# A change to a kernel

A Trainium2 kernel in raw Bass. Each change is traced through the code before it is run; then its result is given, and at the end why.

## The inputs

From the reference program:

~~~python
D_MODEL = 1024
BATCH = 1
SEQ = 256
DEPTH = 2
HEAD_DIM = 64
DIL_PAIRS = ((128, 1), (512, 4), (2048, 16))
N_DIL_GROUPS = len(DIL_PAIRS)
DIL_HEADS_PER_GROUP = 4
DIL_HEADS = N_DIL_GROUPS * DIL_HEADS_PER_GROUP
SB_HEADS = 4
DIL_WIDTH = DIL_HEADS * HEAD_DIM
SB_WIDTH = SB_HEADS * HEAD_DIM
DIL_OUT_WIDTH = DIL_HEADS_PER_GROUP * HEAD_DIM
N_BRANCHES = 2
IN_COLS = 3 * DIL_WIDTH + 3 * SB_WIDTH + N_BRANCHES * D_MODEL
D_FF = 2816
CONV_WIDTH = 3
ROPE_THETA = 500000.0
ROPE_DIM = HEAD_DIM // 4
Q_BLOCK = 128
NORM_EPS = 1e-5
MAX_POS_OFFSET = 4096
MASK_VALUE = -1e30
CHUNK = 64
N_MEM = 256
EPS = 1e-6
NEG_INF = -1e30
H_A = 8
DH_A = 64
D_LAT = 128
H_IDX = 8
DH_IDX = 64
TOPK_MAX = 256
H_B = 4
DH_B = 64
H_C = 16
H_C_KV = 2
G_C = H_C // H_C_KV
DH_C = 64
WINDOW = 128
WIN_CHUNKS = WINDOW // CHUNK
BAND = (WIN_CHUNKS + 1) * CHUNK
H_X = 4
DH_X = 64
D_FF_2 = 4 * D_MODEL
N_BUCKETS = 32
MAX_DIST = 1024
H_BIAS = H_A + H_B + H_C
N_EVEN = (DEPTH + 1) // 2
N_ODD = DEPTH // 2
def setup_inputs(seed=0):
    out = dict(first_inputs(seed))
    for name, value in second_inputs(seed + 1).items():
        if name != "x":
            out[name + "_2"] = value
    return out
def setup_inputs(seed=0):
    import zlib
    import numpy as np
    out = dict(_drawn_inputs(seed))
    spreads = {}
    factors = {'od_sinks_2': 8.0}
    for name, (base, spread) in spreads.items():
        noise = np.random.default_rng([zlib.crc32(name.encode()), seed]).standard_normal(out[name].shape)
        drawn = base * np.exp(spread * noise) if base else spread * noise
        out[name] = __import__('jax').numpy.asarray(drawn.astype(out[name].dtype))
    for name, factor in factors.items():
        out[name] = (out[name] * factor).astype(out[name].dtype)
    return out
~~~

## The kernel

This version passes the check below. Parts that the changes do not touch are left out, as marked.

~~~python
from contextlib import ExitStack
import concourse.bass as bass
import numpy as np
from concourse import mybir
F32 = mybir.dt.float32
F32R = mybir.dt.float32r
BF16 = mybir.dt.bfloat16
I32 = mybir.dt.int32
ALU = mybir.AluOpType
ACT = mybir.ActivationFunctionType
AX = mybir.AxisListType
P = 128
TT = 2
SEQ = TT * P
D = 1024
KD = D // P
DEPTH = 2
HD = 64
DIL = (1, 4, 16)
DIL_WINDOW = (128, 512, 2048)
NG, HG = 3, 4
QKV1 = 3072
GC = 256
NGC = 2 * D // GC
FF1 = 2816
FB = 256
NFB = FF1 // FB
FF2 = 4096
MB = 256
NMB = FF2 // MB
EV_COLS = 2760
OD_COLS = 1280
HA, HB, HC, HX = 8, 4, 16, 4
TOPK = 64
IN2_ORDER = ((1, 2, 0, 3, 4, 5), (0, 2, 1))
EVEN_GROUPS = {9: [("qi", 0), ("qi", 1)], 10: [("ki",), ("uk",)], 11: [("idx", 0, 0), ("idx", 0, 1)], 12: [("idx", 0, 2), ("idx", 0, 3)],
               13: [("ck",), ("qkb", 0)], 14: [("idx", 1, 0), ("qa", 0)], 15: [("idx", 1, 1), ("qa", 1)], 16: [("idx", 1, 2)],
               17: [("idx", 1, 3), ("qkb", 1)], 18: [("qkb", 2), ("ka", 0)], 19: [("ka", 1), ("va", 0)], 20: [("va", 1)], 99: [("qkb", 3)]}
ODD_GROUPS = {5: [("qk2", 0)], 6: [("qk2", 1)], 9: [("qk2", 4)], 99: [("qk2", 2), ("qk2", 3)]}
O2_GROUPS = (2, 3, 0, 1), (0, 1, 2, 3)
O2_CHUNKS = (KD // 2, 0), (0, KD // 2)
NBUCKET = 32
NBIAS = HA + HB + HC
ODD_NORMS = (23, 26)
# ... lines 45 to 52 stand in the diff
PB_AT = 1
WIDE_LAG, PAIR_LAG = 2, 2
BIG = 1e30
SENTINEL = -3e38
SCALE = HD ** -0.5
EPS1, EPS2 = 1e-5, 1e-6
LAM_INIT = 0.8 - 0.6
TWO_PI = 2.0 * np.pi
PI_HI, PI_MID = 6.28125, float(np.float32(TWO_PI - 6.28125))
PI_LO = float(np.float32(TWO_PI - 6.28125 - np.float64(np.float32(TWO_PI - 6.28125))))
ROUND = 12582912.0
CH = 2048
RAW = 3
HALF = CH // 2
HL = 4
C_ID, C_ONE, C_TRI, C_SBM, C_ADM, C_HOT, C_INV = 0, 128, 256, 384, 768, 1024, 1536
C_COLS = 1544
M_COLS = 3 * P + 3 * SEQ
BAND_SKEW = 16
BAND_LOADS = P // BAND_SKEW
BAND_W = 512
PITCH = 512
def shape_constants():
    c = np.zeros((P, C_COLS), np.float32)
    i = np.arange(P)
    c[:, C_ID:C_ID + P] = np.eye(P)
    c[:, C_ONE:C_ONE + P] = 1.0
    c[:, C_TRI:C_TRI + P] = i[:, None] >= i[None, :]
    q = np.arange(SEQ)
    c[:, C_SBM:C_SBM + SEQ] = BIG * (i[:, None] >= q[None, :])
    c[:, C_SBM + SEQ:C_SBM + SEQ + P] = BIG * (i[:, None] >= i[None, :])
    c[:64, C_ADM + 192:C_ADM + 256] = -BIG
    r = np.arange(383)
# ... lines 86 to 94 left out
    for qt in range(TT):
# ... lines 96 to 125 left out
def build_network(nc, a, out):
# ... lines 127 to 171 left out
    for l in range(DEPTH):
        even = l % 2 == 0
# ... lines 174 to 178 left out
        w, cols = (a["ev_w_in_2"][0], EV_COLS) if even else (a["od_w_in_2"][0], OD_COLS)
        for j in IN2_ORDER[l % 2]:
            plan.job(("in2", l, j), wide(w, 512 * j, min(512, cols - 512 * j)))
        for keys in (EVEN_GROUPS if even else ODD_GROUPS).values():
# ... lines 183 to 186 left out
        w = a["ev_w_out_2"][0] if even else a["od_w_out_2"][0]
# ... lines 188 to 229 left out
    with ExitStack() as ctx:
# ... lines 231 to 243 left out
        proj = sb("proj", [P, TT, QKV1])
# ... lines 245 to 247 left out
        o_nat = sb("o_nat", [P, TT, D])
# ... lines 249 to 261 left out
        ps = ctx.enter_context(nc.psum_tensor("ps", [P, 8, 512], F32))
# ... lines 263 to 287 left out
        gain_rows = o_nat[0:GAIN_ROWS - 2, 0, :]
# ... lines 289 to 319 left out
        pe_out = sem("pe_out")
# ... lines 321 to 323 left out
        ev_act = sem("ev_act")
# ... lines 325 to 391 left out
        sink_exp = sem("sink_exp")
        block = ctx.enter_context(nc.Block())
        def yb(tt, c):
            return 2 * tt + c % 2
        def in2_banks(l, p):
            late = (((4, (6, 2)), (5, (7, 3))), ((1, (1, 6)), (2, (7, 3))))[l % 2]
            return dict(late).get(p, (yb(0, p), yb(1, p)))
        def yxb(tt, c):
            return ((2, 3), (0, 1))[tt][c]
        def y2b(tt, c):
            return 6 * c + tt
        def unit(qt, slot, w, parts, bias, pv, o_bank, o_col, sel_mask=None):
            return dict(qt=qt, slot=slot, w=w, parts=parts, bias=bias, pv=pv, o_bank=o_bank, o_col=o_col, sel=sel_mask)
        def half(i):
            return 64 * (i % 2)
        def dilated_units():
            us = []
            for qt in range(TT):
                nk = P * (qt + 1)
                for h in range(HG):
                    parts, pv = [], []
                    for g in range(NG):
                        i = g * HG + h
                        b = half(i)
                        parts.append((g * nk, nk, qT[b:b + 64, i // 2, qt * P:qt * P + P], qT[b:b + 64, 6 + i // 2, 0:nk]))
                        pv += [proj[:, s, 1536 + i * HD:1536 + i * HD + HD] for s in range(qt + 1)]
                    at = (0, 3 * P)[qt]
                    us.append(unit(qt, h, 3 * nk, parts, dil_mask[:, at:at + 3 * nk], pv, 6, (qt * HG + h) * HD))
            return us
        def head_unit(qt, q, k, nk_of, bias, v, slot, o, masked):
            nk = nk_of(qt)
            return unit(qt, slot, nk, [(0, nk, q(qt), k(nk))], bias(qt, nk), [v(s) for s in range(nk // P)], *o(qt),
# ... lines 424 to 429 stand in the diff
            return lambda qt, nk: band[:, h, SEQ - nk:SEQ]
        def even_heads():
            hs = []
            for i in range(2 * HB):
# ... lines 434 to 440 stand in the diff
            for i in range(HA):
# ... lines 442 to 448 stand in the diff
            for i in range(HC):
                b, kv = half(i), i // 8
                hs.append((lambda qt, i=i, b=b: qT[b:b + 64, i // 2, qt * P:qt * P + P],
                           lambda nk, kv=kv, b=b: qT[b:b + 64, 8 + kv, 0:nk], causal, band_of(i),
                           lambda s, kv=kv: proj[:, s, 1152 + HD * kv:1152 + HD * kv + HD], i, out_at(HD * i), False))
            return hs
        def cross_heads():
            hs = []
            for i in range(HX):
                b = half(i)
                hs.append((lambda qt, i=i, b=b: qT[b:b + 64, i // 2, qt * P:qt * P + P],
                           lambda nk, i=i, b=b: qT[b:b + 64, 2 + i // 2, 0:nk], lambda qt: SEQ, lambda qt, nk: None,
                           lambda s, i=i: kvn[:, s, 256 + HD * i:256 + HD * i + HD], i, lambda qt, i=i: (6 + qt, HD * i), False))
            return hs
        stages = []
        for l in range(DEPTH):
            stages.append((("dil", l), dilated_units()))
        for l in range(DEPTH):
            if l % 2 == 0:
                heads = even_heads() + dsa_heads()
            else:
                heads = odd_heads()
            us = [head_unit(qt, *h) for j in range(0, len(heads), 2) for qt in range(TT) for h in heads[j:j + 2]]
            stages.append((("even" if l % 2 == 0 else "odd", l), us))
            stages.append((("cross", l), [head_unit(qt, *h) for qt in range(TT) for h in cross_heads()]))
        first_unit, n_units = {}, 0
        units_of = {}
        for k, us in stages:
            for d in us:
                d["wide"] = us[-1]["w"] > SEQ
                d["deep"] = k[0] == "cross"
                d["joint"] = k[0] == "even" and d["slot"] < 2 * HB
# ... lines 481 to 484 left out
        for k, us in stages:
            for i, d in enumerate(us):
                if d["wide"]:
                    eng = ("dve", "act")[i % 2]
                elif k[0] == "even":
# ... lines 490 to 494 left out
        n_joint = 2 * HB * TT // 2
# ... lines 496 to 499 left out
        for key in [k for l in range(DEPTH) for k in (("mix", l), ("ffn", l))] + [("final", 0)] + \
# ... lines 501 to 507 left out
        def wait_product(eng, key, tt, c=1):
            if c == 0 and key in by_columns:
                eng.wait_ge(cols_out, TT * by_columns.index(key) + tt + 1)
# ... lines 511 to 531 left out
        def evs_act2(l, what, j=0):
# ... lines 533 to 536 left out
            place = IN2_ORDER[l % 2].index(j) if what == "in2" else 0
# ... lines 538 to 558 left out
        def scores_of(u, d):
            if d["wide"]:
                return ps[:, 2 * (u % 2):2 * (u % 2) + 2, :].rearrange("p b n -> p (b n)")[:, 0:d["w"]]
            if d["deep"]:
                return ps[:, u % 4, 0:d["w"]]
            return ps[:, u % 2, 0:d["w"]]
        def scores_pair(u):
            return ps[:, u % 4:u % 4 + 2, 0:SEQ]
        def turned(u, d):
            if d["wide"]:
                return ps[:, 4:6, :].rearrange("p b n -> p (b n)")[:, 0:d["w"]]
            at = d["w"] * (u % 2)
            return ps[:, 4 + u // 2 % 2, at:at + d["w"]]
        def pair_width(d):
            return d["w"] if d["joint"] else 2 * d["w"]
        def turned_pair(u, d):
            return ps[:, 4 + u // 2 % 2, 0:pair_width(d)]
        def values_of(u, d, pair=False):
            if d["wide"]:
                at = 3072 + 768 * (u % 2)
                return work[:, at:at + d["w"]]
            at = 3072 + 512 * (u // 2 % 3)
            if pair:
                return work[:, at:at + pair_width(d)]
            at += d["w"] * (u % 2)
            return work[:, at:at + d["w"]]
        def bank_of(key):
            if key[0] == "qk2" and key[2] in (2, 3):
                return {2: 7, 3: 3}[key[2]]
            if key[0] == "qkx" and key[2] == 2:
                return 5
            if key[0] == "ox":
                return key[2]
# ... lines 592 to 598 stand in the diff
        def group_ready(eng, key):
            eng.wait_ge(pe_grp, plan.groups[key] + 1)
        @block.sync
        def _(sp):
            sp.dma_start(ident, a["cst"][:, C_ID:C_ID + P]).then_inc(ident_in, 16)
            x_src = a["x"][0].rearrange("(t p) d -> p t d", p=P)
            first = plan.chunks[0][2][0][2]
            kh, h = KD // 4, HALF
            sp.dma_start(x[:, :, 0:512], x_src[:, :, 0:512]).then_inc(x_in, 16)
            sp.dma_start(raw[:, 0, 0:h].rearrange("p (k n) -> p k n", k=kh), first[:, 0:kh, :]).then_inc(first_half_in, 16)
            sp.dma_start(x[:, :, 512:D], x_src[:, :, 512:D]).then_inc(x_rest_in, 16)
            sp.dma_start(raw[:, 0, h:CH].rearrange("p (k n) -> p k n", k=kh), first[:, kh:2 * kh, :]).then_inc(landed[0], 16)
            for n in range(1, NCH):
                kc, cols, srcs = plan.chunks[n]
                if n == RAW:
                    sp.dma_start(cst[:, P:], a["cst"][:, P:]).then_inc(cst_in, 16)
                    sp.dma_start(conv_rows[0:6, :], a["conv_w"].rearrange("l i d -> (l i) d")).then_inc(rows_in, 16)
                    sp.dma_start(conv_rows[6:8, :], a["conv_b"]).then_inc(rows_in, 16)
                    sp.dma_start(work[0:NBUCKET, 3840:3840 + NBIAS], a["rel_bias_table_2"]).then_inc(rows_in, 16)
                    sp.dma_start(gain_rows[0:2, :], a["norm_ffn"]).then_inc(rows_in, 16)
                    sp.dma_start(gain_rows[2:14, :], a["norm_g_2"].rearrange("l i d -> (l i) d")).then_inc(rows_in, 16)
                    sp.dma_start(gain_rows[14:16, :], a["xa_mem_norm_2"]).then_inc(rows_in, 16)
                    sp.dma_start(gain_rows[16:17, :], a["norm_final"].unsqueeze(0)).then_inc(rows_in, 16)
                    sp.dma_start(pos_i[:], a["positions"].rearrange("a (t p) -> p (a t)", p=P),
                                 allow_slow_non_contiguous=True).then_inc(pos_in, 16)
                if n >= RAW:
                    sp.wait_ge(hi_done, 2 * (n - RAW + 1))
                    sp.wait_ge(lo_done, 2 * (n - RAW + 1))
                dst = raw[:, n % RAW, 0:kc * cols].rearrange("p (k n) -> p k n", k=kc)
                for c0, w, src in srcs:
                    sp.dma_start(dst[:, :, c0:c0 + w], src).then_inc(landed[n % RAW], 16)
            out_dst = out[0].rearrange("(t p) d -> p t d", p=P)
            for c in range(2):
# ... lines 632 to 635 left out
        def _(pool):
# ... lines 637 to 658 left out
            for l in range(DEPTH):
# ... lines 660 to 670 left out
                if l == DEPTH - 1:
                    pool.wait_ge(pe_grp, plan.groups["mix", l, 3] + 1)
                    pool.dma_start(o_nat[:], a["mem_2"][0].rearrange("(t p) d -> p t d", p=P)).then_inc(mem_in, 16)
# ... lines 674 to 676 left out
                for b in range(NFB):
# ... lines 678 to 682 left out
                    if l == DEPTH - 1 and 1 <= b <= BAND_LOADS:
                        pool.wait_ge(ulo, g)
                        band_load(0, HA + HB, b - 1)
# ... lines 686 to 700 left out
            for l in range(DEPTH):
# ... lines 702 to 705 left out
                if l % 2 == 0:
                    root(("ckv", l), 2)
                    parts = [[o_nat[:, qt, c0:c0 + 512].rearrange("p (h d) -> p h d", d=P) for c0 in (512, 0)] for qt in range(TT)]
# ... lines 709 to 712 left out
                    total, r = small[:, 2:2 + TT, 0:HB], small[:, 4:4 + TT, 0:HB]
                    nc.gpsimd.tensor_tensor(r, total, small[:, 0, 0:TT * HB].rearrange("p (t h) -> p t h", t=TT), ALU.pow).then_inc(diff_step, 1)
                    pool.wait_ge(diff_step, l // 2 + 1)
                    for qt, (o, t) in enumerate(parts):
                        nc.gpsimd.tensor_tensor(o, o, r[:, qt].unsqueeze(2).to_broadcast([P, HB, P]), ALU.mult).then_inc(diff_ready, 1)
                for k, key in enumerate(("y2", "yx", "ym")):
                    if key == "ym" and l + 1 < DEPTH:
                        pool.dma_start(o_nat[:], a["mem_2"][0].rearrange("(t p) d -> p t d", p=P)).then_inc(mem_in, 16)
                        for i in range(BAND_LOADS):
                            pool.wait_ge(m_lo, NMB * l + i + 4)
                            band_load(HA + HB, HC, i)
# ... lines 724 to 735 left out
        def _(pe):
# ... lines 737 to 851 left out
            def spare(n, bank):
                for _ in range(n):
                    nc.tensor.matmul(ps[:, bank, :], ident_b[:], ident_b[:].unsqueeze(1).to_broadcast([P, 4, P]), start=True, stop=True)
            def stream(tag, l, src, ready, gs=(0, 1, 2, 3), spares=(0, 0, 0), ahead=2):
                turned, waited = [0], [0]
                def turn_to(i):
                    while turned[0] <= min(i, 3):
                        t = turned[0]
                        if t == 0 and spares[0]:
                            spare(spares[0], spares[2])
# ... lines 862 to 866 left out
                def need(i):
                    while waited[0] <= i:
                        turn_to(waited[0] + ahead - 1)
                        if waited[0] == 0 and spares[1]:
                            spare(spares[1], spares[2])
                        pe.wait_ge(grp_dve, plan.by_number[plan.groups[tag, l, gs[waited[0]]]][2])
                        waited[0] += 1
                return dict(turn_to=turn_to, need=need, place=gs.index, ahead=ahead)
# ... lines 875 to 957 left out
            def memory_stream(l):
                return stream("mem", l, o_nat, lambda h: pe.wait_ge(mem_in, 16 * (l + 1)))
# ... lines 960 to 962 left out
            spare(2, 0)
# ... lines 964 to 983 left out
            for l in range(DEPTH):
                def turn_qk(g):
                    c0 = 2 * P * g if g < 6 else 2304 + 2 * P * (g - 6)
                    turn_blocks(("qk1", l, g), [proj[:, tt, c0 + b * P:c0 + (b + 1) * P] for b in range(2) for tt in range(TT)])
# ... lines 988 to 1027 left out
                for h in range(HG):
                    pe.wait_ge(sb_att, HG * l + h + 1)
                    att = sba(h)
                    v = [proj[:, s, 2816 + h * HD:2816 + (h + 1) * HD] for s in range(TT)]
                    nc.tensor.matmul(ps[:, 6, h * HD:(h + 1) * HD], att[:, 0:P], v[0], start=True, stop=True)
                    at = (HG + h) * HD
                    nc.tensor.matmul(ps[:, 6, at:at + HD], att[:, P:SEQ], v[0], start=True, stop=False)
                    nc.tensor.matmul(ps[:, 6, at:at + HD], att[:, SEQ:384], v[1], start=False, stop=True).then_inc(sb_o, 1)
                def turn_branch(g):
                    c0 = 512 * ("a", "b").index(g)
                    turn_blocks(("y1", l, g), [o_nat[:, tt, c0 + b * P:c0 + (b + 1) * P] for b in range(2) for tt in range(TT)])
# ... lines 1039 to 1060 left out
                sm = stream("mix", l, o_nat, lambda h: pe.wait_ge(mixed, 4 * l + 2 * h + 2), ahead=1)
# ... lines 1062 to 1094 left out
            for l in range(DEPTH):
                even = l % 2 == 0
# ... lines 1097 to 1100 left out
                cols = EV_COLS if even else OD_COLS
                order = IN2_ORDER[l % 2]
                def blocks_of(c0):
                    return [proj[:, tt, c0 + b * P:c0 + (b + 1) * P] for b in range(2) for tt in range(TT)]
                def taken(*k):
                    pe.wait_ge(grp_act, plan.by_number[plan.groups[(k[0], l) + k[1:]]][1])
                def even_group(k):
# ... lines 1108 to 1114 left out
                    elif k[0] == "ck":
                        pe.wait_ge(c_ready, 2)
                        turn_blocks(key, [proj[:, tt, 512:640] for tt in range(TT)])
# ... lines 1118 to 1142 left out
                            mm = nc.tensor.matmul(bank[:, b * SEQ:(b + 1) * SEQ], ukT[:, 2 * k[1] + b, :], kicT[:, 1, :], start=True, stop=True)
                        mm.then_inc(pe_grp, 1)
                    else:
                        bank = group_bank(key)
                        nc.tensor.matmul(bank, kicT[:, 1, k[1] * P:k[1] * P + P], uv, start=True, stop=True).then_inc(pe_grp, 1)
                def odd_group(k):
                    g = k[1]
                    if g < 4:
                        pe.wait_ge(ev_act, evs_act2(l, "in2", g // 2))
                        turn_blocks(("qk2", l, g), blocks_of(2 * P * g))
                    else:
                        pe.wait_ge(kdup_ready, 2)
                        turn_blocks(("qk2", l, g), [kdup2(tt, kv) for kv in range(2) for tt in range(TT)])
                def groups_at(s):
                    for k in (EVEN_GROUPS if even else ODD_GROUPS).get(s, ()):
                        (even_group if even else odd_group)(k)
                def in2_half(p, h):
                    j = order[p]
                    banks = in2_banks(l, p)
                    c, half_of = divmod(h, 2)
                    n = min(512, cols - 512 * j)
                    half_chunk(plan.jobs["in2", l, j][c], half_of, mhi, mlo, c * (KD // 2), [[(0, n, banks[tt])] for tt in range(TT)],
                               c == 0, c == 1, sx if p == 0 else None)
                last = len(order) - 1
                for s in range(4 * last + (0 if even else 2)):
                    p, h = divmod(s, 4)
                    if h == 0 and p >= 2:
                        pe.wait_ge(ev_act, evs_act2(l, "in2", order[p - 2]))
                    groups_at(s)
                    in2_half(p, h)
                if even:
                    groups_at(4 * last)
# ... lines 1175 to 1187 stand in the diff
                        if i in EVEN_TURNS:
                            so["turn_to"](EVEN_TURNS.index(i))
                    so = stream("o2", l, o_nat, lambda h: pe.wait_ge(o_ready, o_counts["dsa", l]) if h else pe.wait_ge(diff_ready, TT * (l // 2 + 1)),
                                O2_GROUPS[0])
                    attention(("even", l), even_waits)
                else:
                    so = stream("o2", l, o_nat, lambda h: pe.wait_ge(o_ready, o_counts[("odd a", "odd b")[h], l]), O2_GROUPS[1])
                    pe.wait_ge(grp_dve, plan.by_number[plan.groups["qk2", l, 4]][2])
                    taken("qk2", 1)
                    def odd_waits(i):
                        if i in (0, 2):
                            in2_half(last, 2 + i // 2)
                        if i == 8:
                            groups_at(99)
                        if i + 1 == HC:
                            pe.wait_ge(grp_dve, plan.by_number[plan.groups["qk2", l, 2]][2])
                            taken("qk2", 3)
                        if i in ODD_TURNS:
                            so["turn_to"](ODD_TURNS.index(i))
                    attention(("odd", l), odd_waits)
                wide_job(("out2", l, 0), mhi, mlo, [y2b(0, 0), y2b(1, 0)], stream=so, ks=O2_CHUNKS[l % 2])
                wide_job(("out2", l, 1), mhi, mlo, [y2b(0, 1), y2b(1, 1)], ks=O2_CHUNKS[l % 2])
                sxx = stream("xx", l, x, x_half(x_count("y2", l)))
                memory_half(l, "k", 0, 2)
                sxx["turn_to"](1)
                memory_half(l, "k", 1, 2, middle=lambda: sxx["turn_to"](2))
                sxx["turn_to"](3)
                def query(tt, gs):
                    n = plan.jobs["wq", l][0]
                    for g in gs:
                        m = 2 * n + g // 2
                        if tt == 0:
# ... lines 1220 to 1236 left out
                def turn_query(tt):
                    pe.wait_ge((q0_ready, q1_ready)[tt], l + 1)
                    turn_blocks(("qkx", l, 1 + tt), [proj[:, tt, b * P:(b + 1) * P] for b in range(2)])
# ... lines 1240 to 1256 left out
                def turn_cross(tt):
                    pe.wait_ge(o_ready, o_counts["cross", l] - 1 + tt)
                    turn_blocks(("ox", l, tt), [o_nat[:, tt, b * P:(b + 1) * P] for b in range(2)])
                def first_up():
# ... lines 1261 to 1270 left out
                    spare(2, 7)
# ... lines 1272 to 1339 left out
        def _(act):
# ... lines 1341 to 1369 left out
            def stream_hi(tag, l, hi, row=None, gs=range(4), col=None):
                for g in gs:
# ... lines 1372 to 1374 left out
                    if col is not None:
                        nc.scalar.activation(hi[:, 2 * g:2 * g + 2, :], two(bank), ACT.Copy, scale=col).then_inc(grp_act, 1)
# ... lines 1377 to 1382 left out
            def take(key, dst, scale=1.0, cols=512, func=ACT.Copy):
                group_ready(act, key)
                bank = ps[:, bank_of(key), 0:cols]
                nc.scalar.activation(dst, bank, func, scale=scale).then_inc(grp_act, 1)
            def blocks(t, b0, n=2):
                return t[:, b0:b0 + n, :].rearrange("p b n -> p (b n)")
            def attention(key, each=None):
                us, u0 = units_of[key], first_unit[key]
                n, wide_units = len(us), us[-1]["wide"]
                slots = 2 if wide_units else 4
                def exponents(i):
                    u, d = u0 + i, us[i]
                    act.wait_ge(at_t, u + 1)
                    if u >= slots:
                        act.wait_ge(at_x, u - slots + 1)
                    s = d["slot"]
                    nc.scalar.activation(step_of(1536, u, d), step_of(0, u, d), ACT.Exp, scale=-1.0,
                                         bias=low[:, d["qt"], s:s + 1], accum_out=den[:, d["qt"], s:s + 1]).then_inc(at_e, 1)
                if wide_units:
                    for i in range(n + WIDE_LAG):
                        if each:
                            each(i)
                        if i < n:
                            exponents(i)
                        j = i - WIDE_LAG
                        if j >= 0 and copied_by[u0 + j][0] == "act":
                            act.wait_ge(at_x, u0 + j + 1)
                            if u0 + j >= 2:
                                act.wait_ge(at_o, u0 + j - 1)
                            nc.scalar.copy(values_of(u0 + j, us[j]), turned(u0 + j, us[j])).then_inc(at_ya, 1)
                    return
                for i in range(0, n + 2 * PAIR_LAG, 2):
# ... lines 1415 to 1428 stand in the diff
            def memory_hi(l, n0):
                split_half(n0 + 1)
                stream_hi("mem", l, ahi, row=gain_row["mem", l], gs=(0, 1))
                split_half(n0 + 3)
                stream_hi("mem", l, ahi, row=gain_row["mem", l], gs=(2, 3))
            def memory_product(l, which, bank):
                act.wait_ge(rstd_ready, rs_count["mem", l])
                product(("kv", l, which), 1)
                c0 = 256 * ("k", "v").index(which)
                for tt in range(TT):
                    nc.scalar.activation(kvn[:, tt, c0:c0 + 256], ps[:, bank, 256 * tt:256 * tt + 256], ACT.Copy,
                                         scale=rstd[:, NORM["mem", l], tt:tt + 1]).then_inc(ev_act, 1)
            act.dma_start(first_rows, a["norm_mix"]).then_inc(gains_in, 16)
            act.wait_ge(ident_in, 16)
            nc.scalar.copy(ident_b[:], ident).then_inc(ident_b_ready, 1)
            group_ready(act, "gains")
            nc.scalar.copy(gains[:, :, 0:2], ps[:, bank_of("gains"), 0:2 * KD].rearrange("p (k r) -> p k r", k=KD)).then_inc(grp_act, 1)
            act.wait_ge(grp_act, plan.by_number[plan.groups["gains"]][1])
            def take_conv():
                group_ready(act, "conv")
                bank = ps[:, bank_of("conv"), :]
                nc.scalar.copy(conv[:].rearrange("p k r -> p (k r)"), bank[:, 0:GAINS_AT])
                nc.scalar.copy(gains[:, :, 2:GAIN_ROWS], bank[:, GAINS_AT:GAINS_AT + KD * (GAIN_ROWS - 2)].rearrange("p (k r) -> p k r", k=KD)
                               ).then_inc(grp_act, 1)
                group_ready(act, "bias")
                nc.scalar.activation(band_rows, ps[0:NBIAS, 4 + plan.groups["bias"] % 2, :], ACT.Copy, scale=-1.0).then_inc(grp_act, 1)
            for l in range(DEPTH):
                m0 = 2 * plan.jobs["in1", l, 0][0]
                for g in range(4):
                    if l == 0 or g >= 2:
                        stream_hi("x1", l, ahi, row=gain_row["x1", l], gs=(g,))
                    split_half(m0 + (g if g < 2 else g + 2))
# ... lines 1461 to 1463 left out
                for j in range(QKV1 // 512):
                    split_half(2 * plan.jobs["in1", l, j][-1] + 4)
                    scaled(("in1", l, j), ("x1", l), lambda tt: proj[:, tt, 512 * j:512 * j + 512], 512, [yb(0, j), yb(1, j)])
# ... lines 1467 to 1549 left out
            for l in range(DEPTH):
                even = l % 2 == 0
# ... lines 1552 to 1561 left out
                cols = EV_COLS if even else OD_COLS
                order = IN2_ORDER[l % 2]
                def in2_out(j):
                    n = min(512, cols - 512 * j)
                    scaled(("in2", l, j), ("x2", l), lambda tt: proj[:, tt, 512 * j:512 * j + n], n, in2_banks(l, order.index(j)))
                def even_take(k):
# ... lines 1568 to 1577 left out
                        nc.scalar.activation(dst, src, ACT.Relu).then_inc(grp_act, 1)
                    elif k[0] == "qi":
                        take(key, blocks(qiT, 2 * k[1]))
                    elif k[0] == "ki":
                        take(key, kicT[:, 0, :], cols=SEQ)
                    elif k[0] == "ck":
                        take(key, kicT[:, 1, :], cols=SEQ)
                    elif k[0] == "qkb":
                        take(key, blocks(qT, 2 * k[1]), scale=-SCALE if k[1] < 2 else 1.0)
                    elif k[0] == "qa":
                        take(key, blocks(qT, 8 + 2 * k[1]), scale=-SCALE)
                    elif k[0] == "uk":
                        take(key, blocks(ukT, 0, 4))
                    elif k[0] == "ka":
                        take(key, blocks(qT, 12 + 2 * k[1]))
                    else:
                        take(key, proj[:, k[1], 0:512])
                def odd_take(k):
                    if k[1] % 2:
                        take(("qk2", l, k[1]), blocks(qT, 2 * k[1]), scale=-SCALE)
                n0 = 2 * plan.jobs["in2", l, order[0]][0]
                last = 4 * (len(order) - 1)
                def takes_at(s):
                    for k in (EVEN_GROUPS if even else ODD_GROUPS).get(s, ()):
                        (even_take if even else odd_take)(k)
                for s in range(last + (1 if even else 2)):
                    if s == 4 and l == 0:
                        split_half(n0 + 7)
                    if s % 4 == 0 and s:
                        in2_out(order[s // 4 - 1])
                    split_half(n0 + min(s + 3, last + 3))
                    takes_at(s)
                split_half(n0 + last + 3)
# ... lines 1611 to 1617 stand in the diff
                if even:
                    act.wait_ge(lam_arg, 2)
                    act.wait_ge(sub_ready, 1)
                    nc.scalar.activation(small[:, 7, 0:2], small[:, 6, 0:2], ACT.Exp).then_inc(lam_exp, 1)
                    n0 = 2 * plan.jobs["out2", l, 0][0]
                    def even_between(i):
                        last_product(i)
                        if i in EVEN_SPLITS:
                            split_half(n0 + EVEN_SPLITS[i])
                        if i == 34:
                            stream_hi("o2", l, mhi, gs=(2,), col=sub_col)
                    attention(("even", l), each=even_between)
                else:
                    def sink_share(part):
                        heads = slice(8 * part, 8 * part + 8)
                        for qt in range(TT):
                            act.wait_ge(sink_arg, 2 * part + qt + 1)
                            nc.scalar.activation(small[:, 12 + qt, heads], small[:, 14 + qt, heads], ACT.Exp).then_inc(sink_exp, 1)
                    n0 = 2 * plan.jobs["out2", l, 0][0]
                    def odd_between(i):
                        last_product(i)
                        if i == 18:
                            sink_share(0)
                        if i in ODD_SPLITS:
                            split_half(n0 + 2 + ODD_SPLITS.index(i))
                        if i == 34:
                            stream_hi("o2", l, mhi, gs=(0,))
                    split_half(n0 + 1)
                    attention(("odd", l), each=odd_between)
                    sink_share(1)
                g0, g1, g2, g3 = O2_GROUPS[l % 2]
                n0 = 2 * plan.jobs["out2", l, 0][0]
                split_half(n0)
                stream_hi("o2", l, mhi, gs=(g1,), col=sub_col if even else None)
# ... lines 1652 to 1669 left out
                nc.scalar.activation(proj[:, 0, 0:256], ps[:, 6, 0:256], ACT.Copy, scale=rstd[:, NORM["xx", l], 0:1]).then_inc(q0_ready, 1)
# ... lines 1671 to 1734 left out
        def _(dve):
# ... lines 1736 to 1763 left out
            def stream_lo(tag, l, hi, lo, row=None, gs=range(4), col=None):
                for g in gs:
# ... lines 1766 to 1769 left out
                    if col is not None:
                        nc.vector.scalar_tensor_tensor(out=lo[:, at, :], in0=two(bank), scalar=col, in1=hi[:, at, :].bitcast(F32),
# ... lines 1772 to 1850 left out
            def norm_out(key, first, n, dst, ended, sums=True, outputs=True):
                us, u0 = units_of[key], first_unit[key]
                d = us[first]
                qt, s, bank, col = d["qt"], d["slot"], d["o_bank"], d["o_col"]
# ... lines 1855 to 1861 left out
                if outputs:
                    nc.vector.tensor_tensor(dst, ps[:, bank, col:col + n * HD].rearrange("p (h d) -> p h d", d=HD),
                                            r.unsqueeze(2).to_broadcast([P, n, HD]), ALU.mult).then_inc(o_ready, 1)
            def heads_of(t, tt, c0, n, d=HD):
                return t[:, tt, c0:c0 + n * d].rearrange("p (h d) -> p h d", d=d)
# ... lines 1867 to 1871 left out
            def memory_squares(l):
                dve.wait_ge(mem_in, 16 * (l + 1))
                squares(("mem", l), lambda tt: o_nat[:, tt, :], D, junk=junk2)
# ... lines 1875 to 1898 left out
            for l in range(DEPTH):
# ... lines 1900 to 1927 left out
                for j in range(QKV1 // 512):
                    split_half(2 * plan.jobs["in1", l, j][-1] + 5)
                    if j == 2:
                        dve.wait_ge(ev_act, evs_act(l, 2))
                        dve.wait_ge(trig_done, 1)
                        qk = proj[:, :, 0:1536].rearrange("p t (h d) -> p t h d", d=HD)
# ... lines 1934 to 1964 left out
                for tt in range(TT):
                    nc.vector.tensor_copy(o_nat[:, tt, 512:768], ps[:, 6, SEQ * tt:SEQ * (tt + 1)]).then_inc(o_ready, 1)
# ... lines 1967 to 1979 left out
                for qt in range(TT):
                    norm_out(("dil", l), HG * qt, HG, heads_of(o_nat, qt, 0, HG), TT * HG)
# ... lines 1982 to 1985 left out
                def gate_a(c, n):
                    for tt in range(TT):
                        product(("pa", l), tt, c)
                        o = o_nat[:, tt, 512 * c:512 * c + 512]
                        n = mark(nc.vector.tensor_tensor(o, ps[:, 4 + 2 * c + tt, :], gates[:, tt, 512 * c:512 * c + 512], ALU.mult))
                    after(n)
                    for tt in range(TT):
                        o = o_nat[:, tt, 512 * c:512 * c + 512]
# ... lines 1994 to 2142 left out
            for l in range(DEPTH):
                even = l % 2 == 0
# ... lines 2145 to 2169 left out
                nc.vector.memset(band[0:64, 0:(HA + HB) if even else HC, 192:256], BIG)
                if not even:
                    nc.vector.memset(band[64:128, 0:HC, 0:64], BIG)
                def latent_sums():
                    dve.wait_ge(ev_act, evs_act2(l, "in2", 2))
                    kd = kdup[:, 0:256].rearrange("p (t i d) -> p t i d", t=TT, i=2)
                    nc.vector.tensor_copy(kd, proj[:, :, 1152:1216].unsqueeze(2).to_broadcast([P, TT, 2, HD])).then_inc(kdup_ready, 1)
                    squares(("ckv", l), lambda tt: proj[:, tt, 512:640], P)
                def latent_out():
                    dve.wait_ge(misc_in, 16 * 4)
                    dve.wait_ge(rstd_ready, rs_count["ckv", l])
                    for tt in range(TT):
                        c = proj[:, tt, 512:640]
# ... lines 2183 to 2193 left out
                def index_sum(qt, g):
# ... lines 2195 to 2198 left out
                    for i in range(2):
                        h = 4 * (g // 2) + g % 2 + 2 * i
                        ins = nc.vector.scalar_tensor_tensor(out=cand[qt][:, 0:nk], in0=relu_i[:, t % 2, i * SEQ:i * SEQ + nk],
                                                             scalar=proj[:, qt, 1216 + h:1217 + h], in1=adm if h == 0 else cand[qt][:, 0:nk],
# ... lines 2203 to 2217 left out
                def odd_keys():
                    dve.wait_ge(ev_act, evs_act2(l, "in2", 2))
                    kd = kdup.rearrange("p (t k i d) -> p t k i d", t=TT, k=2, i=2)
                    for tt in range(TT):
                        ins = nc.vector.tensor_copy(kd[:, tt], proj[:, tt, 1024:1152].rearrange("p (k d) -> p k d", d=HD).unsqueeze(2)
                                                    .to_broadcast([P, 2, 2, HD]))
# ... lines 2224 to 2235 left out
                        latent_out()
                    if s == 10:
                        lambda_sums()
                    if s in (11, 12):
                        index_sum(0, 2 * (s - 11))
                        index_sum(0, 2 * (s - 11) + 1)
                    if 13 <= s <= 15:
                        top_rounds(0, (0, 3, 6)[s - 13], (3, 6, 8)[s - 13])
                    if 15 <= s <= 18:
                        index_sum(1, s - 15)
                    if s >= 18:
                        top_rounds(1, (0, 3, 6)[s - 18], (3, 6, 8)[s - 18])
                def odd_step(s):
                    if s == 5:
                        qk2_take(0)
                    if s == 8:
                        odd_keys()
                    if s == 9:
                        qk2_take(4)
                last = 4 * (len(order) - 1)
                for s in range(last + (1 if even else 2)):
                    if even:
                        split_half(n0 + min(s + 3, last + 3))
                        even_step(s)
                    else:
                        odd_step(s)
                        split_half(n0 + min(s + 3, last + 3))
                split_half(n0 + last + 3)
                if even:
                    nlam = small[:, 7, 2:3]
                    n0 = 2 * plan.jobs["out2", l, 0][0]
                    def diff_out(qt):
# ... lines 2268 to 2274 stand in the diff
                            dve.wait_ge(lam_exp, 1)
                            link(nc.vector.tensor_tensor(nlam, small[:, 7, 1:2], small[:, 7, 0:1], ALU.subtract))
                            link(nc.vector.tensor_scalar(nlam, nlam, -LAM_INIT, None, ALU.add))
                        if i in EVEN_LOWS:
                            split_half(n0 + EVEN_LOWS[i])
                        if i in DIFF_OUTS:
                            diff_out(DIFF_OUTS.index(i))
                        if i in DIFF_SUMS:
                            qt = DIFF_SUMS.index(i)
                            dve.wait_ge(diff_sq, TT * (l // 2) + qt + 1)
                            total = small[:, 2 + qt, 0:HB]
                            link(nc.vector.tensor_reduce(total, heads_of(o_nat, qt, 0, HB, P), AX.X, ALU.add))
                            nc.vector.tensor_scalar(total, total, P * EPS2, None, ALU.add).then_inc(diff_sum, 1)
                        if i == 34:
                            stream_lo("o2", l, mhi, mlo, gs=(2,), col=sub_col)
                    attention(("even", l), each=even_between)
                else:
                    def odd_norm(qt, part, sums=True, outputs=True):
                        norm_out(("odd", l), 16 * part + 2 * qt, 8, heads_of(o_nat, qt, 512 * part, 8), 16 * (part + 1), sums, outputs)
                    def sink_args(part):
                        heads = slice(8 * part, 8 * part + 8)
                        dve.wait_ge(at_t, first_unit["odd", l] + 16 * (part + 1))
                        for qt in range(TT):
                            nc.vector.tensor_tensor(small[:, 14 + qt, heads], low[:, qt, heads], nsink[:, heads], ALU.subtract).then_inc(sink_arg, 1)
                    def odd_between(i):
                        if i == 10:
                            qk2_take(2)
                        if i == 16:
                            sink_args(0)
                        if i == 20:
                            dve.wait_ge(sink_exp, TT)
                            for qt in range(TT):
                                odd_norm(qt, 0, outputs=False)
                        if i in ODD_NORMS:
                            odd_norm(ODD_NORMS.index(i), 0, sums=False)
                        if i == 32:
                            sink_args(1)
                        if i in ODD_LOWS:
                            split_half(n0 + 1 + ODD_LOWS.index(i))
# ... lines 2314 to 2320 left out
                if even:
                    stream_lo("o2", l, mhi, mlo, gs=(g1,), col=sub_col)
                    for qt in range(TT):
                        norm_out(("even", l), 4 * HB + 2 * qt, HA, heads_of(o_nat, qt, 0, HA), 4 * HB + 2 * HA)
# ... lines 2325 to 2353 left out
                    nc.vector.tensor_reduce(low[:, d["qt"], d["slot"]:d["slot"] + 2], scores_pair(u), AX.X, ALU.min).then_inc(at_t, 2)
# ... lines 2355 to 2359 left out
                def query_out():
                    dve.wait_ge(rstd_ready, rs_count["xx", l])
                    wait_turned(dve, plan.jobs["wq", l][0])
                    nc.vector.tensor_scalar(proj[:, 1, 0:256], ps[:, 7, 0:256], rstd[:, NORM["xx", l], 1:2], None, ALU.mult).then_inc(q1_ready, 1)
# ... lines 2364 to 2406 left out
                norm_out(("cross", l), 0, HX, heads_of(o_nat, 0, 0, HX), HX)
                split_half(n0 + 14)
                cross_lo(0)
                norm_out(("cross", l), HX, HX, heads_of(o_nat, 1, 0, HX), TT * HX)
# ... lines 2411 to 2480 left out
~~~

## The check

Each version is built for the chip and then run in the instruction-level simulator with its race detector on. The run must end, and the outputs must be finite and agree with the reference within bounds. A version can fail by a data race, a semaphore race, a deadlock, NaN or inf, wrong values, a read of memory that it has not written, or a refusal by the build. The simulator fills memory that was never written with NaN and refuses most reads of bytes that still belong to an earlier tile.

## Change 1, to the kernel above

~~~diff
--- before.py
+++ after.py
@@ -45,8 +45,10 @@
 ODD_TURNS = (31, 33)
 ODD_SPLITS = (2, 8)
 ODD_LOWS = (1, 3, 9)
-EVEN_SPLITS = {2: 1, 4: 2, 6: 3}
-EVEN_LOWS = {3: 1, 5: 2, 7: 3}
+EVEN_FILL = (0, 2, 4, 6)
+EVEN_SPARES = range(10, 17, 2)
+EVEN_SPLITS = {2: 0, 26: 1, 30: 2}
+EVEN_LOWS = {3: 0, 27: 1, 31: 2}
 DIFF_OUTS = (21, 23)
 DIFF_SUMS = (23, 25)
 EVEN_TURNS = (33, 35)
@@ -424,6 +426,8 @@
                         sel[:, (0, P)[qt]:(0, P)[qt] + nk] if masked else None)
         def out_at(col):
             return lambda qt: ((6, 2)[qt] + col // 512, col % 512)
+        def out_beside(col):
+            return lambda qt: ((7, 3)[qt], col)
         def causal(qt):
             return P * (qt + 1)
         def band_of(h):
@@ -434,7 +438,7 @@
                 b = half(i)
                 hs.append((lambda qt, i=i, b=b: qT[b:b + 64, i // 2, qt * P:qt * P + P],
                            lambda nk, i=i, b=b: qT[b:b + 64, 4 + i // 2, 0:nk], causal, band_of(HA + i // 2),
-                           lambda s, i=i: proj[:, s, 2248 + P * (i // 2):2248 + P * (i // 2) + P], i, lambda qt, i=i: ((7, 3)[qt], P * (i // 2)), False))
+                           lambda s, i=i: proj[:, s, 2248 + P * (i // 2):2248 + P * (i // 2) + P], i, out_at(P * (i // 2)), False))
             return hs
         def dsa_heads():
             hs = []
@@ -442,7 +446,7 @@
                 b = half(i)
                 hs.append((lambda qt, i=i, b=b: qT[b:b + 64, 8 + i // 2, qt * P:qt * P + P],
                            lambda nk, i=i, b=b: qT[b:b + 64, 12 + i // 2, 0:nk], causal, band_of(i),
-                           lambda s, i=i: proj[:, s, HD * i:HD * i + HD], 2 * HB + i, out_at(HD * i), True))
+                           lambda s, i=i: proj[:, s, HD * i:HD * i + HD], 2 * HB + i, out_beside(HD * i), True))
             return hs
         def odd_heads():
             hs = []
@@ -592,7 +596,7 @@
             if key[0] == "o2" and key[1] % 2 and key[2] < 2:
                 return (6, 2)[key[2]]
             if key[0] == "o2" and key[1] % 2 == 0 and key[2] >= 2:
-                return (7, 3)[key[2] - 2]
+                return (6, 2)[key[2] - 2]
             if key[0] == "xm":
                 return (4, 5, 2, 3)[key[3]]
             return 4 + plan.groups[key] % 2
@@ -1175,13 +1179,15 @@
                     pe.wait_ge(ev_act, evs_act2(l, "in2", order[-3]))
                     taken("qkb", 2)
                     def even_waits(i):
-                        if i < 4:
-                            in2_half(last, i)
+                        if i in EVEN_FILL:
+                            in2_half(last, EVEN_FILL.index(i))
+                        if i in EVEN_SPARES:
+                            spare(1, 3)
                         if i == 0:
                             groups_at(99)
-                        if i == 1:
+                        if i == 7:
                             taken("qkb", 3)
-                        if i == 5:
+                        if i == 9:
                             pe.wait_ge(ev_act, evs_act2(l, "in2", order[-1]))
                         if i + 1 == 4 * HB:
                             pe.wait_ge(sel_ready, TT)
@@ -1415,14 +1421,14 @@
                     if each:
                         each(i)
                         each(i + 1)
-                    if i < n:
-                        exponents(i)
-                        exponents(i + 1)
                     j = i - 2 * PAIR_LAG
                     if j >= 0 and copied_by[u0 + j][0] == "act":
                         act.wait_ge(at_x, u0 + j + 2)
                         act.wait_ge(at_o, u0 + j - 4)
                         nc.scalar.copy(values_of(u0 + j, us[j], True), turned_pair(u0 + j, us[j])).then_inc(at_ya, 1)
+                    if i < n:
+                        exponents(i)
+                        exponents(i + 1)
             def spread_row(key, l):
                 act.wait_ge(row_out, row_at(key, l))
                 nc.scalar.copy(rstd_row, ps[:, 0, 0:SEQ]).then_inc(row_ready, 1)
@@ -1611,7 +1617,7 @@
                 def last_product(i):
                     if i == 1 and even:
                         takes_at(99)
-                    if i == 5:
+                    if i == (8 if even else 5):
                         in2_out(order[-1])
                     if i == 11 and not even:
                         takes_at(99)
@@ -2268,7 +2274,7 @@
                         dve.wait_ge(at_o, first_unit["even", l] + 4 * HB - 2 + 2 * qt)
                         r, total = (t[:, qt, 0:2 * HB].rearrange("p (h m) -> p h m", m=2)[:, :, 0] for t in (rden, den))
                         link(nc.vector.reciprocal(r, total))
-                        nc.vector.tensor_tensor(heads_of(o_nat, qt, 512, HB, P), ps[:, (7, 3)[qt], :].rearrange("p (h d) -> p h d", d=P),
+                        nc.vector.tensor_tensor(heads_of(o_nat, qt, 512, HB, P), ps[:, (6, 2)[qt], :].rearrange("p (h d) -> p h d", d=P),
                                                 r.unsqueeze(2).to_broadcast([P, HB, P]), ALU.mult).then_inc(diff_taken, 1)
                     def even_between(i):
                         if i == 0:
~~~

### Trace

1. Hunks in order.
- Constants: `EVEN_FILL`, `EVEN_SPARES` (10, 12, 14, 16); `EVEN_SPLITS` {2:0, 26:1, 30:2} and `EVEN_LOWS` {3:0, 27:1, 31:2} place the out2 weight splits later.
- `out_beside`: banks (7, 3) by query tile.
- Differential heads: outputs move from banks (7, 3) to `out_at`, banks (6, 2).
- DSA heads: outputs move from (6, 2) to (7, 3).
- `bank_of`: even o2 groups 2 and 3 move from (7, 3) to (6, 2).
- PE `even_waits`: last in2 halves at i = 0, 2, 4, 6; spare matmuls into bank 3; `taken("qkb", 3)` from 1 to 7; the `ev_act` wait from 5 to 9.
- ACT pair loop: value copy precedes exponents.
- ACT `last_product`: even evacuation from i = 5 to 8.
- DVE `diff_out`: reads banks (6, 2).

2. Output columns. Differential i = 0..7 gives columns 128*(i//2) = 0, 128, 256, 384, so `out_at` yields 6 or 2 with `col // 512` = 0. `diff_out` reads `ps[:, (6, 2)[qt], :]`, 512 columns as 4 by 128: same banks, same layout. DSA i = 0..7 gives 64*i up to 448 plus 64 = 512, one bank. `norm_out` takes `d["o_bank"]` from units 16 and 18, so it follows to 7 and 3 by itself.

3. Banks of the last in2 products. Even `late` puts p=4 in (6, 2) and p=5 in (7, 3). `order` is (1, 2, 0, 3, 4, 5), so p=5 is j=5, columns 2560..2759. The halves at 0, 2, 4, 6 accumulate in (7, 3); no differential output lands there now. Scores use `u % 2`, banks 0 and 1; turned pairs use 4 and 5. No other start clears 7 or 3 before i = 9.

4. Does a differential output overwrite bank 6 or 2 before p=4 is evacuated? The explicit wait before attention reaches only `order[-3]`, and the `order[-1]` wait is now at i = 9. ACT copies pair j at i = j + 4, so unit 0's value product can come near i = 4, ahead of that wait. On ACT, `in2_out(order[s // 4 - 1])` at s = 20 evacuates `order[4]`, and s = 20 is in `range(last + 1)`. That precedes every `exponents(i)` in the ACT stream. The value product of unit 0 needs turned exponents, hence `at_e` from an ACT instruction later than both evacuations. The Trainium skill's page on PSUM calls the ScalarE queue strict FIFO and says engine-attached increments fire on completion; the printed code also depends on this where the `conv` copy carries no increment and the following `gains` copy does. Bank reuse is ordered through `at_e`. The wait that holds PE's turn behind `at_e` is in unprinted lines, but a turn of exponents cannot be correct without one.

5. The same chain carries the values. Head pair h reads proj columns 2248 + 128h: h=0 is 2248..2375, h=1 is 2376..2503, both in chunk j=4 (2048..2559), evacuated at s = 20. h=2 is 2504..2631 and needs j=5; its first unit is 8, with values copied at iteration 12. The PE wait at i = 9 stands before that. Units 0 to 7 need only j=4, so moving the wait to 9 removes nothing they use.

6. Is `taken("qkb", 3)` at 7 too late? Group qkb 3 fills qT blocks 6 and 7, read as `4 + i // 2` by heads 4..7. Pair order gives units 0..3 heads 0,1; 4..7 heads 2,3; 8 heads 4. The pattern `i + 1 == 4 * HB` waits at 15 for unit 16, so 7 is the matching place for unit 8. The earlier wait also protected the group's PSUM bank, 4 or 5, which turned pairs reuse. `takes_at(99)` runs in ACT `each(1)`, before `exponents(0)`; the first turn depends on that `at_e`. FIFO order closes the bank too.

7. Does the evacuation at ACT i = 8 hang? ACT iteration 8 waits for PE `even_waits(6)`. PE reaches that after finishing work on earlier pairs, which needs exponents and copies from ACT iterations up to 6. The halves' splits end at `split_half(n0 + last + 3)` on both engines before attention. PE then waits at i = 9 for an increment ACT issues before its iteration-8 copy. No edge points backwards.

8. ACT reorder: at iteration i the copy for j = i-4 waits `at_x` of j+1 and `at_o` of j-4 before `exponents(i)`. Those turns need exponents of j, issued at iteration i-4. Scores i need their bank freed by the DVE minimum of earlier units, not exponents i. `at_o >= u0 + j - 4` names units through j-5, whose value copies were made iterations ago. At i = 4, j = 0: exponents 0..3 are issued already, enough for the turn. At i = 34, j = 30: all exponents are issued. No cycle is seen, whether PE turns at a lag of one pair or two. Odd uses the same loop.

9. Spares: `spare(1, 3)` first runs at 10, after the wait at 9, so ACT has finished reading bank 3. The last is at 16. The first DSA unit for bank 3 is unit 18, later on the same PE queue, and its group starts afresh. Operands are `ident_b`, written at the start.

10. o2 turns: group 2 goes to bank 6 at i = 33, group 3 to bank 2 at 35. The stream waits `diff_ready`, and Pool multiplies only after DVE filled o_nat from 6 and 2; so both banks are drained. DSA outputs now sit in 7 and 3, apart from these. Later out2 c=1 takes banks 6 and 7 by `y2b`; group 2's bank is consumed by `stream_lo` and awaited in `need`, while bank 7 is read by `norm_out` before `o_ready` allows groups 0 and 1.

11. Splits. Repeated calls with `min(s + 3, last + 3)` and the old jump to n0+1 show `split_half` works up to its argument. Half n0 at i = 2 reuses the slot of half n0-4, consumed at PE i = 0; later ones have more slack. Half n0+3 is no longer split inside attention. ACT and DVE must reach it afterwards, in left-out lines; a later call for job 1 would include it. This one point stays unseen on the page.

12. Weighing: the bank exchange is complete in writer, reader and turn. The riskiest access is the unit 0 product into bank 6; it closes at `in2_out(order[s // 4 - 1])`, which precedes the exponents on ACT. A remaining hang over half n0+3 is possible but unsupported. The forecast is that this version passes.

Verdict before the run: it passes the check (chance of passing: 82 in 100).

### Result

The version passed the check. It also gave the right result on a Trainium2 chip.

## Why change 1 passed

A near version failed with a data race:

~~~text
PsumBankConflict: PSUM bank conflict (core 0): Activation READ(ps) and the earlier PE WRITE(ps) both use PSUM bank 3, partitions 0-31, and nothing orders them: the earlier instruction is PE instruction #4507 and engine Activation is only synchronized with PE instructions through #4501.
Prior Instruction I-6020 :  PE Matmult out=[dt.float32@ps_set+1536:[[4096, 128], [1, 512]]] in=[dt.bfloat16@ident_b_set:[[128, 128], [0, 4], [1, 128]], dt.bfloat16@ident_b_set:[[128, 128], [1, 128]]] start_tensor_calc=True stop_tensor_calc=True tile_size=(128, 128) tile_position=(0, 0) 
[cut]
~~~

From that version to this one:

~~~diff
--- before.py
+++ after.py
@@ -47,5 +47,5 @@
 ODD_LOWS = (1, 3, 9)
 EVEN_FILL = (0, 2, 4, 6)
-EVEN_SPARES = range(8, 17, 2)
+EVEN_SPARES = range(10, 17, 2)
 EVEN_SPLITS = {2: 0, 26: 1, 30: 2}
 EVEN_LOWS = {3: 0, 27: 1, 31: 2}
@@ -1188,5 +1188,5 @@
                         if i == 7:
                             taken("qkb", 3)
-                        if i == 13:
+                        if i == 9:
                             pe.wait_ge(ev_act, evs_act2(l, "in2", order[-1]))
                         if i + 1 == 4 * HB:
~~~

The riskiest point is bank 3. The last in2 product, p=5, sits in `(5, (7, 3))`, and ACT evacuates it with `in2_out(order[-1])`, moved to `i == (8 if even else 5)`. The new `spare(1, 3)` matmuls write that same bank with `start=True`. What orders them is the PE wait `pe.wait_ge(ev_act, evs_act2(l, "in2", order[-1]))`, now at `i == 9`, with `EVEN_SPARES` starting at 10: every spare stands behind ACT's read on the PE queue.

The near version has the spares at 8, 10, 12, 14, 16 and that wait at 13. Its spares at 8, 10 and 12 precede the wait. Its message names exactly such a matmul: `ident_b_set` operands, out in bank 3, PE instruction #4507, against an Activation read of bank 3 synchronized with PE only through #4501. Which spare #4507 is, the message does not say; likely the one at 8. The rule, that two engines' accesses to one bank and quadrant must be ordered, is in the message and in the Trainium skill's page on PSUM, which calls a real collision a hardware error.

The differential outputs left (7, 3), so they no longer meet the unfinished p=5 product; DSA outputs enter 7 and 3 from unit 16 on.

The trace in hindsight. The forecast was right. Step 9 decided it: spares start at 10, behind the wait at 9, and the near run shows that order to be the one that matters. Step 12 named a different access, unit 0 into bank 6, as the riskiest; step 4 rests it partly on an unprinted wait that holds PE's turn behind `at_e`.

Step 8's "names units through j-5" is consistent with the code: `at_o >= u0 + j - 4` is a count of completed units, which covers local units 0 to j-5 if `at_o` rises once per unit; the printed waits, such as the one in `diff_out`, suggest this, but the increment itself is not printed.

Step 11 leaves half n0+3 to left-out lines, and steps 7, 8 and 10 lean on unprinted PE and stream code; the pass settles their doubts for the simulator, and the chip run gave the right result.

To carry over. When filler matmuls are added into a PSUM bank that another engine still has to evacuate, check on the issuing queue that the wait for that evacuation stands before the first filler, at its actual loop index.
